# A change to a kernel

A Trainium2 kernel in raw Bass. Each change is traced through the code before it is run; then its result is given, and at the end why.

## The inputs

From the reference program:

~~~python
D_MODEL = 1024
BATCH = 1
SEQ = 512
DEPTH = 2
DEC_BATCH = 8
DEC_SEQ = 8
PAST_LEN = 4096
PAGE_SIZE = 128
EXPAND = 2
D_MIX = EXPAND * D_MODEL
HEAD_DIM = 64
H_A = D_MIX // (2 * HEAD_DIM)
H_B = D_MIX // (2 * HEAD_DIM)
H_KV_B = 2
R_B = H_B // H_KV_B
A_PATTERNS = ((128, 1), (512, 4), (2048, 16))
A_WINDOW = 2048
CMP_BLOCK = 32
CMP_HIDDEN = 128
SLC_BLOCK = 64
SLC_TOPN = 16
SLC_QBLOCK = 64
WIN_B = 512
WIN_QBLOCK = 128
C_DK = 128
C_DV = 128
H_C = D_MIX // C_DK
C_CHUNK = 64
N_EVEN = (DEPTH + 1) // 2
N_ODD = DEPTH // 2
ALPHA = (2 * DEPTH) ** 0.25
BETA = (8 * DEPTH) ** -0.25
SCALE = HEAD_DIM ** -0.5
LN_EPS = 1e-5
RMS_EPS = 1e-6
NEG = -1e30
FORCE = 1e4
AB_SIZES = (H_A * HEAD_DIM,) * 4 + (H_B * HEAD_DIM,) + (H_KV_B * HEAD_DIM,) * 6 + (H_B * HEAD_DIM, 3 * H_B)
AB_COLS = sum(AB_SIZES)
AB_OFFSETS = tuple(int(o) for o in np.cumsum(AB_SIZES)[:-1])
AB_VALUE_SLOTS = (2, 6, 8, 10)
kernel_name = 'hybrid_dilated_nsa_hgrn2_step'
~~~

The reference program's inputs, by name, type and shape:

~~~text
x_prompt: float32 [1, 512, 1024]
x_sample: float32 [8, 8, 1024]
cache_a_k: float32 [1, 8, 2048, 16, 64]
cache_a_v: float32 [1, 8, 2048, 16, 64]
cache_b_cmp_k: float32 [1, 320, 128, 2, 64]
cache_b_cmp_v: float32 [1, 320, 128, 2, 64]
cache_b_slc_k: float32 [1, 320, 128, 2, 64]
cache_b_slc_v: float32 [1, 320, 128, 2, 64]
cache_b_win_k: float32 [1, 8, 512, 2, 64]
cache_b_win_v: float32 [1, 8, 512, 2, 64]
state_c: float32 [1, 8, 16, 128, 128]
page_table: int32 [8, 32]
w_in_ab: float32 [1, 1024, 6960]
w_out_ab: float32 [1, 2048, 1024]
cmp_pe_k: float32 [1, 32, 64]
cmp_w1_k: float32 [1, 2048, 128]
cmp_w2_k: float32 [1, 128, 64]
cmp_pe_v: float32 [1, 32, 64]
cmp_w1_v: float32 [1, 2048, 128]
cmp_w2_v: float32 [1, 128, 64]
w_in_c: float32 [1, 1024, 8192]
c_norm_g: float32 [1, 2048]
w_out_c: float32 [1, 2048, 1024]
lb_param: float32 [2, 2048]
ln_g: float32 [2, 1024]
ln_b: float32 [2, 1024]
~~~

## The kernel

This version passes the check below. Parts that the changes do not touch are left out, as marked.

~~~python
from contextlib import ExitStack
import numpy as np
import concourse.bass as bass
from concourse import mybir
ALU = mybir.AluOpType
ACT = mybir.ActivationFunctionType
AX_X = mybir.AxisListType.X
F32 = mybir.dt.float32
I32 = mybir.dt.int32
U32 = mybir.dt.uint32
P = 128
D_MODEL = 1024
KD = D_MODEL // P
SEQ = 512
NB = 8
NT = 8
TS = NB * NT
TOK = SEQ + TS
TILES = SEQ // P
HD = 64
HA = 16
HB = 16
KVB = 2
RB = HB // KVB
# ... lines 25 to 28 left out
CB = 32
NBLK = PAST // CB
PBLK = SEQ // CB
NSEL = PAST // 64 + 1
CHID = 128
# ... lines 34 to 46 left out
    def __init__(self, eng, sem, start=0):
        self.eng, self.sem, self.start, self.steps = eng, sem, start, 0
# ... lines 49 to 53 left out
    kept, last = None, None
# ... lines 55 to 62 left out
        Space.last = self
        return self.stack.__exit__(*a)
    def clear_last(self, sp):
        for sem in Space.last.sems:
            sp.sem_clear(sem)
    def sb(self, name, shape, dt=F32):
        return self.stack.enter_context(self.nc.sbuf_tensor(f"{self.tag}_{name}", shape, dt))
    def bank(self, name, shape=(P, 512)):
        return self.stack.enter_context(self.nc.psum_tensor(f"{self.tag}_{name}", list(shape), F32))
    def sem(self, name):
        self.sems.append(self.sem_stack.enter_context(self.nc.semaphore(f"{self.tag}_{name}")))
        return self.sems[-1]
    def pool_dma_sem(self, name):
        return Space.kept.enter_context(self.nc.semaphore(f"{self.tag}_{name}"))
def turn_tokens(nc, rows, xT, ident, ident_in, page_loads, page_rows, ahead):
    with Space(nc, "t0") as s:
        x = s.sb("x", [P, TILES + 1, D_MODEL])
        turned = [s.bank(f"turned{b}", (P, 4, P)) for b in range(4)]
        x_ready = [s.sem(f"x_ready{m}") for m in range(TILES + 1)]
        turn_done, copied, ident_ready, pages_ready = (s.sem(n) for n in ("turn_done", "copied", "ident_ready", "pages_ready"))
# ... lines 83 to 120 left out
AB_UNITS = ([("b", KC, 408, 0, 0), ("b", KC + 408, 360, 0, 1)] + [("k", KA + 512 * i, 512, 0, i) for i in range(2)]
# ... lines 122 to 133 left out
def project_ab(nc, xT, main, main_in, w_in, z, qT, gT, kv, kv_b, sgl, cmp_weights, pe_bias, pTc, vd, zs, ident, d, moved):
    NU, HALF = len(AB_UNITS), SEQ // 2
    N_ROWS = sum(u[0] in "bk" for u in AB_UNITS)
# ... lines 137 to 160 left out
    stored = [Space.kept.enter_context(nc.semaphore(f"pab_stored{u}")) for u in range(2)]
# ... lines 162 to 167 left out
    with Space(nc, "pab") as s:
# ... lines 169 to 172 left out
        NCHUNK, HG = CB * HD // P, P // PBLK
        w1 = gT[0][:, 0:4, :].rearrange("p a (b n) -> p (a b) n", n=CHID)
        xc = gT[0][:, 4:8, :].rearrange("p a c -> p (a c)")[:, 0:2 * NCHUNK * (KVB * PBLK + 1)].rearrange("p (u k n) -> p u k n", u=2, k=NCHUNK)
        sc = gT[1][:, 0:2, :].rearrange("p a (b h n) -> p (a b) h n", b=2, h=HB)
        w2 = s.sb("second", [CHID, 3, HD])
# ... lines 178 to 184 left out
        turned, blocks_read, hid_done, h_ready, hid_read, m_done, kc_ready, vc_ready = (
            s.sem(n) for n in ("turned", "blocks_read", "hid_done", "h_ready", "hid_read", "m_done", "kc_ready", "vc_ready"))
# ... lines 187 to 191 left out
        def weights_in(engine, u):
            group = [x for x in range(u + 1) if (x >= N_ROWS) == (u >= N_ROWS) and x % 2 == u % 2]
            sem = slot_in[u % 2] if u >= N_ROWS else (main_in, other_in)[u % 2]
            engine.wait_ge(sem, 16 * sum(len(ab_loads(w_in, AB_UNITS[x], buffer(x)[0])) for x in group))
        with nc.Block() as block:
# ... lines 197 to 213 left out
            def _(pe):
# ... lines 215 to 281 left out
                def rows(u):
# ... lines 283 to 476 left out
            def _(pool):
                def load_first(u):
                    wa = cmp_weights[u][1]
# ... lines 480 to 482 left out
                for u in range(NU):
# ... lines 484 to 495 left out
                    if u == 0:
                        load_first(0)
                        for v, (pe, wa, wb) in enumerate(cmp_weights):
                            pool.dma_start(xc[:, v, :, KVB * PBLK:], pe.rearrange("e (k c) d -> (e c d) k", c=2).unsqueeze(2),
                                           allow_slow_non_contiguous=True).then_inc(cw_in, 16)
                            for side in range(2 - v):
                                pool.dma_start(w2[:, 2 * v + side, :], wb.rearrange("e h d -> (e h) d")).then_inc(cw_in, 16)
# ... lines 503 to 516 left out
        for c, width, sample, rows in samples:
# ... lines 518 to 520 left out
    def all_published(engine):
        engine.wait_ge(published, 16 * n_published)
    def rows_stored(engine):
        for u in (NU - 2, NU - 1):
            engine.wait_ge(stored[u % 2], z_count[u])
    return finish, all_published, rows_stored
class Norm:
# ... lines 528 to 534 left out
        self.bias = s.sb("bias", [P, D_MODEL])
# ... lines 536 to 538 left out
    def load(self, sp):
        sp.dma_start(self.gain[:, :], self.gain_row.broadcast_to([P, D_MODEL])).then_inc(self.gain_ready, 16)
        sp.dma_start(self.bias[:, :], self.bias_row.broadcast_to([P, D_MODEL])).then_inc(self.gain_ready, 16)
# ... lines 542 to 544 left out
        for half in range(2):
# ... lines 546 to 559 left out
def attend_prompt(nc, qT, gT, kv, kv_b, sgl, pTc, vd, ident, bias_p, out, finish, ahead):
    UNITS = [("A", p, p) for p in range(8)] + [(kind, r, 8 + r) for r in range(RB) for kind in "SW"]
    NU, NJ = len(UNITS), TILES * len(UNITS)
# ... lines 563 to 565 left out
    with Space(nc, "ap") as s:
        bias = [s.sb(f"bias{u}", [P, 2, SEQ]) for u in range(2)]
        kT_a = [s.sb(f"kTa{u}", [P, SEQ]) for u in range(2)]
        kT_b = {"S": s.sb("kTs", [P, SEQ]), "W": s.sb("kTw", [P, SEQ])}
# ... lines 570 to 573 left out
        bT = [s.bank(f"bT{h}") for h in range(2)]
# ... lines 575 to 601 left out
        with nc.Block() as block:
            @block.sync
            def _(sp):
# ... lines 605 to 607 left out
                for grp in range(16):
                    if grp >= 2:
                        sp.wait_ge(s_read, 8 * (grp - 1 if grp - 2 < 8 else 8 + 2 * (grp - 9)))
                    sp.dma_start(bias[grp % 2][:, :, :], bias_p[grp]).then_inc(bias_in[grp % 2], 16)
# ... lines 612 to 691 left out
            def _(act):
                for i in STEPS:
                    if 0 <= i - LAG < NJ:
# ... lines 695 to 699 left out
                        nc.scalar.copy(half_of(j, 0), bT[0][:, 0:cols].rearrange("p (b q) -> p b q", q=HD)).then_inc(t_read[0], 1)
# ... lines 701 to 708 left out
                    if ku is not None:
# ... lines 710 to 712 left out
                        nc.scalar.copy(keys_of(ku)[:, :], bT[0][:, :]).then_inc(t_read[0], 1)
# ... lines 714 to 716 left out
            def _(dve):
                for i in STEPS:
# ... lines 719 to 737 left out
                    if 0 <= i - LAG < NJ:
# ... lines 739 to 743 left out
                        nc.vector.tensor_copy(half_of(j, 1), bT[1][:, 0:cols].rearrange("p (b q) -> p b q", q=HD)).then_inc(t_read[1], 1)
# ... lines 745 to 771 left out
def merge(nc, h, z, o_a, o_cmp, o_slc, o_win, x_prompt, x_sample, w_out, ln_g, ln_b, x1, x1T, ident, arena, ahead_in, rows_stored, loads, next_weights, kept_rows, kept_in):
    n, rows = TS, slice(SEQ, TOK)
    with Space(nc, "mab") as s:
# ... lines 775 to 784 left out
        acc_s, turned = s.bank("acc_s"), [s.bank(f"turned{b}", (P, 4, P)) for b in range(3)]
        w_in = [s.sem(f"w_in{k}") for k in range(16)]
# ... lines 787 to 792 left out
        with nc.Block() as block:
            @block.sync
            def _(sp):
                for k in range(16):
                    if MERGE_W <= k < 8:
                        sp.dma_start(w[k], w_rows[k * P:(k + 1) * P, :]).then_inc(w_in[k], 16)
                    if k >= 8:
                        for g in range(KVB):
                            r = 1024 + 512 * g + 64 * (k - 8)
                            sp.dma_start(w[k][64 * g:64 * g + 64, :], w_rows[r:r + 64, :]).then_inc(w_in[k], 16)
                    if k >= MERGE_H:
                        sp.dma_start(hT[k], h[k]).then_inc(w_in[k], 16)
                    if k == 3:
# ... lines 806 to 809 left out
                        sp.dma_start(gl[:, :, :].rearrange("p a b -> p (a b)"), z[rows, GL:GL + 48]).then_inc(in_ready, 16)
# ... lines 811 to 826 left out
            def _(act):
# ... lines 828 to 830 left out
                for b in range(4):
                    act.wait_ge(turn_done, b + 1)
                    nc.scalar.copy(hs[:, 4 * b:4 * b + 4, :], turned[b % 3][:, :, 0:n]).then_inc(turn_copied, 1)
                def turn_in(i):
                    m = ORDER[i]
                    k = P if m < TILES else n
                    for half in range(2):
                        f = 4 + 2 * i + half
                        act.wait_ge(turn_done, f + 1)
                        nc.scalar.copy(x1T[:, 4 * half:4 * half + 4, m * P:m * P + k], turned[f % 3][:, :, 0:k]).then_inc(turn_copied, 1)
# ... lines 841 to 843 left out
                nc.scalar.copy(y2[:, :], acc_s[n:P, :]).then_inc(y2_ready, 1)
# ... lines 845 to 857 left out
            def _(dve):
# ... lines 859 to 871 left out
                for i, m in enumerate(ORDER):
# ... lines 873 to 878 left out
                    nc.vector.tensor_tensor(x1[0:k, m, :], norm.r[0:k, :], norm.bias[0:k, :], ALU.add).then_inc(normed, 1)
                    dve.wait_ge(normed, i + 1)
            @block.tensor
            def _(pe):
# ... lines 883 to 905 left out
                for k in range(16):
                    if k >= MERGE_H:
                        pe.wait_ge(w_in[k], 16 * ((0 if k < MERGE_W else 1 if k < 8 else 2) + 1))
# ... lines 909 to 945 left out
def attend_sample_a(nc, z, cache_k, cache_v, o, on, ident, consts, arena, ring_in, new_in_ring, next_rows, idx, spare_in):
    NP, NF, NK, RING = HA // 2, 5, 10, 13
    KEYS = NK * P + NT
    QUAD = 4 * NT
    (kc, kl), (vc, vl) = cache_parts(cache_k), cache_parts(cache_v)
    with Space(nc, "sa") as s:
# ... lines 952 to 957 left out
        kT_new = s.sb("kT_new", [P, NP, TS])
# ... lines 959 to 961 left out
        bias, own = s.sb("bias", [P, KEYS]), s.sb("own", [P, 4, HD])
        nmax3, nmax, den, rden = s.sb("nmax3", [P, 3]), s.sb("nmax", [P, 1]), s.sb("den", [P, 1]), s.sb("rden", [P, 1])
        wide = s.sb("wide", [P, 4, HD])
        bT = [s.bank(f"bT{w}") for w in range(4)]
# ... lines 966 to 968 left out
        new_in, copied = ([s.sem(f"{n}{u}") for u in range(2)] for n in ("new_in", "copied"))
        stored = [s.pool_dma_sem(f"stored{u}") for u in range(2)]
        bias_ready, zeroed, turned, scored, s_read, max_ready, exp_done = (
            s.sem(n) for n in ("bias_ready", "zeroed", "turned", "scored", "s_read", "max_ready", "exp_done"))
# ... lines 973 to 977 left out
        def freed(engine, at):
            b, n = parts[at]
            if n < NF:
                engine.wait_ge(turned, key_fill(b, n, 3) + 1)
            else:
                engine.wait_ge(weighed, NF * b + n - NF + 1)
# ... lines 984 to 987 left out
        def copies(n, e):
            return (n - e) // 2 + 1
        with nc.Block() as block:
            @block.sync
            def _(sp):
# ... lines 993 to 1007 left out
                sp.dma_start(bias[:, :], consts["bias_a_s"]).then_inc(bias_ready, 16)
# ... lines 1009 to 1024 left out
            def _(pool):
                for u in range(2):
                    for i in (2 + 2 * u, 3 + 2 * u):
                        freed(pool, max(at for at in range(len(parts)) if at % RING == i))
                    pool.indirect_dma_start(spare[u][:, :], None,
                                            next_rows[u].rearrange("e n (s c) g d -> (e n s) (c g d)", c=CB),
                                            bass.IndirectOffsetOnAxis(ap=idx[:, 0:1], axis=0)).then_inc(spare_in[u], 16)
            @block.tensor
            def _(pe):
                def bank_free(n):
                    if n >= 4:
                        pe.wait_ge(copied[n % 2], copies(n - 4, n % 2))
                    return bT[n % 4]
# ... lines 1038 to 1048 left out
                def scores(b, f):
                    for e in range(2):
                        pe.wait_ge(copied[e], copies(key_fill(b, f, 3), e))
                    if b >= 1 and f % 2 == 0:
                        pe.wait_ge(s_read, 3 * (b - 1) + f // 2 + 1)
                    for half in range(2):
                        for c in range(4):
                            j, rows = 2 * c + half, slice(QUAD * c, QUAD * (c + 1))
                            last = nc.tensor.matmul(bS[f // 2][rows, 2 * P * (f % 2):2 * P * (f % 2 + 1)], q_own[:, b, j, :],
                                                    kT[(NF * b + f) % 3][:, j, :], start=(half == 0), stop=(half == 1))
                    if f == NF - 1:
                        for half in range(2):
                            for c in range(4):
                                j, rows = 2 * c + half, slice(QUAD * c, QUAD * (c + 1))
                                last = nc.tensor.matmul(bS[2][rows, 2 * P:2 * P + NT], q_own[:, b, j, :],
                                                        kT_new[:, j, b * NT:(b + 1) * NT], start=(half == 0), stop=(half == 1))
# ... lines 1065 to 1074 left out
                def weigh(b):
                    for e in range(2):
                        pe.wait_ge(copied[e], copies(weight_fill(b, 2), e))
# ... lines 1078 to 1080 left out
                    for c in range(4):
                        rows, cols = slice(QUAD * c, QUAD * (c + 1)), slice(4 * HD * c, 4 * HD * (c + 1))
                        nc.tensor.matmul(bO[rows, 0:4 * HD], pT_new[:, rows], v_new[b % 2][:, cols], start=True, stop=False)
                    for f in range(NF):
                        at = place[b, NF + f]
                        pe.wait_ge(slot_in[at % RING], 16 * (at // RING) + 16)
                        for t in range(2):
                            for c in range(4):
                                rows, cols = slice(QUAD * c, QUAD * (c + 1)), slice(4 * HD * c, 4 * HD * (c + 1))
                                last = nc.tensor.matmul(bO[rows, 0:4 * HD], pT[:, 2 * f + t, rows], ring[at % RING][:, t, cols],
# ... lines 1091 to 1093 left out
                for n, x in enumerate((k_new, q)):
                    for j in range(NP):
                        last = nc.tensor.transpose(bT[n][:, j * TS:(j + 1) * TS], x[:, j * P:(j + 1) * P], ident[0:TS, 0:TS])
# ... lines 1097 to 1109 left out
            def copy_key(eng, copy, e, b, f):
                for i in range(4):
                    n = key_fill(b, f, i)
                    if n % 2 == e:
# ... lines 1114 to 1116 left out
                        copy(kT[(NF * b + f) % 3][:, 2 * i:2 * i + 2, :].rearrange("p j k -> p (j k)"), bT[n % 4][:, :]).then_inc(copied[e], 1)
            def copy_weights(eng, copy, e, b):
                for i in range(3):
                    n = weight_fill(b, i)
                    if n % 2 == e:
# ... lines 1122 to 1124 left out
                        count = min(4, NK - 4 * i)
                        last = copy(pT[:, 4 * i:4 * i + count, :].rearrange("p t c -> p (t c)"), bT[n % 4][:, 0:count * P])
                        if i == 2:
                            last = copy(pT_new[:, :], bT[n % 4][0:NT, 2 * P:3 * P])
                        last.then_inc(copied[e], 1)
            @block.scalar
            def _(act):
                act.wait_ge(turned, 1)
                nc.scalar.copy(kT_new[:, :, :].rearrange("p j t -> p (j t)"), bT[0][:, :]).then_inc(copied[0], 1)
                for b in range(NB + 1):
                    for f in range(NF):
                        if b < NB:
                            copy_key(act, nc.scalar.copy, 0, b, f)
                        if f == 1 and b >= 1:
                            act.wait_ge(max_ready, b)
                            nc.scalar.activation(sc[(b - 1) % 2][:, :], sc[(b - 1) % 2][:, :], ACT.Exp, bias=nmax[:, :], scale=-1.0,
                                                 accum_out=den[:, :]).then_inc(exp_done, 1)
                        if f == 2 and b >= 1:
                            copy_weights(act, nc.scalar.copy, 0, b - 1)
            @block.vector
            def _(dve):
                def add_bias(b, i):
                    c = slice(512 * i, min(512 * i + 512, KEYS))
# ... lines 1148 to 1150 left out
                    nc.vector.tensor_tensor_reduce(out=sc[b % 2][:, c], in0=bS[i][:, 0:c.stop - c.start], in1=bias[:, c], scale=-1.0,
# ... lines 1152 to 1166 left out
                for half in range(2):
                    for hh in range(2):
                        r, at = slice(HD * hh, HD * hh + HD), 2 * NT * half + NT * hh
                        to = q_own[r, :, :, at:at + NT].rearrange("p b (c s) t -> p b c s t", s=2)[:, :, :, half, :]
                        last = nc.vector.tensor_scalar(to, bT[1][r, :].rearrange("p (c s b t) -> p b c s t", s=2, b=NB, t=NT)[:, :, :, half, :],
                                                       SCALE, None, ALU.mult)
                last.then_inc(copied[1], 1)
                dve.wait_ge(bias_ready, 32)
                for b in range(NB + 1):
                    for f in range(NF):
                        if b < NB:
                            copy_key(dve, nc.vector.tensor_copy, 1, b, f)
                        if f == 2 and b < NB:
                            add_bias(b, 0)
                        if f == 4 and b < NB:
                            add_bias(b, 1)
                        if f == 0 and b >= 1:
                            add_bias(b - 1, 2)
                            dve.wait_ge(s_read, 3 * b)
                            if b >= 2:
                                dve.wait_ge(exp_done, b - 1)
                            nc.vector.tensor_reduce(nmax[:, :], nmax3[:, :], AX_X, ALU.min).then_inc(max_ready, 1)
                        if f == 2 and b >= 1:
                            copy_weights(dve, nc.vector.tensor_copy, 1, b - 1)
                        if f == 4 and b >= 1:
                            outputs(b - 1)
    def out_stored(sp):
        for u in range(2):
# ... lines 1195 to 1226 stand in the diff
                        for g in range(KVB):
                            sp.dma_start(q[:, :, g, :], z[SEQ:TOK, QB + g * RB * HD:QB + (g + 1) * RB * HD].rearrange("p (r d) -> p r d", r=RB)).then_inc(setup_in, 16)
                        for j, c in enumerate((KS, KW)):
                            sp.dma_start(k_old[:, j, :], z[SEQ:TOK, c:c + P]).then_inc(setup_in, 16)
                s.clear_last(sp)
                for to, what, sem in loads:
                    sp.dma_start(to, what).then_inc(sem, 16)
            @block.gpsimd
            def _(pool):
                def gather(i):
                    b, u = divmod(i, 2)
# ... lines 1238 to 1252 stand in the diff
                                                next_rows[u].rearrange("e n (s c) g d -> (e n s) (c g d)", c=CB),
                                                bass.IndirectOffsetOnAxis(ap=idx[:, 0:1], axis=0)).then_inc(first_in[u], 16)
            @block.tensor
            def _(pe):
# ... lines 1257 to 1281 stand in the diff
                    pe.wait_ge(h_ready, i + 1)
                    if i >= 2:
                        pe.wait_ge(m_read, i - 1)
                    if i % 2 == 0:
                        last = nc.tensor.matmul(bM[0][:, 0:KVB * P], w2[0][:, :, :].rearrange("p a d -> p (a d)"),
                                                h[0][:, :, :].rearrange("p g n -> p (g n)"), start=True, stop=True)
                    else:
                        for g in range(KVB):
                            last = nc.tensor.matmul(bM[1][:, g * HD:(g + 1) * HD], h[1][:, g, :], w2[1][:, 0, :], start=True, stop=True)
                    last.then_inc(m_done, 1)
                for f in range(FILLS):
                    fill(0, f)
                pe.wait_ge(setup_in, 16 * 4)
                for r in range(RB):
                    nc.tensor.transpose(bH[0][:, r * TS:(r + 1) * TS], q[:, r, :, :].rearrange("p g d -> p (g d)"), ident[0:TS, 0:TS])
                for j in range(2):
                    last = nc.tensor.transpose(bH[1][:, j * TS:(j + 1) * TS], k_old[:, j, :], ident[0:TS, 0:TS])
# ... lines 1299 to 1305 stand in the diff
                        hidden(i, f)
# ... lines 1307 to 1330 stand in the diff
                    b, u = divmod(i, 2)
                    dve.wait_ge(m_done, i + 1)
                    if u == 0:
                        for g in range(KVB):
                            r = slice(g * HD, (g + 1) * HD)
                            last = nc.vector.tensor_copy(kc[r, b, :], bM[0][r, g * P:(g + 1) * P])
                    else:
                        last = nc.vector.tensor_copy(vc[:, b, :], bM[1][:, 0:P])
                    last.then_inc(m_read, 1)
                def queries():
                    dve.wait_ge(setup, 1)
                    dve.wait_ge(zeroed, 1)
                    for g in range(KVB):
                        rows = slice(g * HD, (g + 1) * HD)
                        last = nc.vector.tensor_scalar(qd[rows, :, g, :, :], bH[0][rows, :].rearrange("p (r b t) -> p b r t", r=RB, b=NB),
                                                       SCALE, None, ALU.mult)
# ... lines 1347 to 1363 stand in the diff
    NOLD = NKT * P
    pool_rows = [p.rearrange("e n (s c) g d -> (e n s) (c g d)", c=CB) for p in pools]
    wk, wv = (c.rearrange("e b (p c) g d -> (e b) p c (g d)", c=4) for c in (win_k, win_v))
    with Space(nc, "sb") as s:
        xk, xv = ([x, y] for x, y in zip(first, second))
        xwk, xwv = ([s.sb(f"{n}{u}", [P, 4, P]) for u in range(2)] for n in ("xwk", "xwv"))
        v_new = [s.sb(f"v_new{u}", [NT, 2, P]) for u in range(2)]
        kT, kT_w = s.sb("kT", [P, NOLD]), s.sb("kT_w", [P, 4 * P])
        sc, sc_w, pc = s.sb("sc", [P, NOLD + NT]), s.sb("sc_w", [P, 4 * P + NT]), s.sb("pc", [P, P])
        pT = [s.sb(f"pT{u}", [P, 4, P]) for u in range(4)]
        pT_w, pT_n = s.sb("pT_w", [P, 4, P]), s.sb("pT_n", [NT, 2, P])
        pT_c = [s.sb(f"pT_c{u}", [P, P]) for u in range(3)]
        bd = [s.sb(f"bd{u}", [P, NKT, P]) for u in range(2)]
        base, slope_c, bias_new, bias_w, group = consts
        score, score2, top, carrier = s.sb("score", [P, NSEL]), s.sb("score2", [P, NSEL]), s.sb("top", [P, 8]), s.sb("carrier", [1, 4])
        drop = s.sb("drop", [P, NSEL - 1, 2])
        ad = s.sb("ad", [P, P])
        low, low_w, nmax, cmax = s.sb("low", [P, 9]), s.sb("low_w", [P, 2]), s.sb("nmax", [P, 2]), s.sb("cmax", [P, 1])
        den4, den, rden, cden = s.sb("den4", [P, 2, 4]), s.sb("den", [P, 2, 3]), s.sb("rden", [P, 3]), s.sb("cden", [P, 2])
        ob = [s.sb(f"ob{u}", [P, 3, HD]) for u in range(2)]
        bT, bS = [s.bank(f"bT{u}") for u in range(3)], [s.bank(f"bS{u}") for u in range(3)]
        bM, bO = s.bank("bM"), s.bank("bO")
        w_in, copied = ([s.sem(f"{n}{u}") for u in range(2)] for n in ("w_in", "copied"))
        stored = [s.pool_dma_sem(f"stored{u}") for u in range(2)]
        xk_in, xv_in = ([sem, s.pool_dma_sem(n)] for sem, n in zip(first_in, ("xk1_in", "xv1_in")))
        turned, scored, s_read, weighed, o_done, o_read = (
            s.sem(n) for n in ("turned", "scored", "s_read", "weighed", "o_done", "o_read"))
# ... lines 1391 to 1394 left out
        for b in range(-1, NB + 1):
            mine, before, after = 0 <= b < NB, b >= 1, b + 1 < NB
            for kind, j in (("K", 0), ("K", 1), ("K", 2), ("P", 0), ("K", 3), ("P", 1), ("K", 4), ("P", 2), ("K", 5), ("Pc", 0),
                            ("P", 3), ("K", 6), ("P", 4), ("K", 7), ("P", 5), ("W", 0), ("P", 6), ("P", 7), ("Pw", 0), ("Pn", 0)):
                if kind in "KW" and mine:
# ... lines 1400 to 1405 left out
        engine = [f[3] for f in fills]
        SCORES = (0, 1, 2, 3, 4, 5, 6, 7, "w", "n")
        def copies(n):
            return engine[n], sum(e == engine[n] for e in engine[:n + 1])
        def score_no(b, j):
            return len(SCORES) * b + SCORES.index(j)
        with nc.Block() as block:
            @block.sync
            def _(sp):
                def load(b):
# ... lines 1416 to 1418 left out
                    sp.dma_start(xwk[u][:, :, :], wk[b]).then_inc(w_in[u], 16)
                    sp.dma_start(xwv[u][:, :, :], wv[b]).then_inc(w_in[u], 16)
                    for j, c in enumerate((VS, VW)):
                        sp.dma_start(v_new[u][:, j, :], z[SEQ + b * NT:SEQ + (b + 1) * NT, c:c + P]).then_inc(w_in[u], 16)
# ... lines 1423 to 1437 left out
            def _(pool):
                def gather(b, x, rows, ready):
                    pool.indirect_dma_start(x[b % 2][:, :, :].rearrange("p c k -> p (c k)"), None, rows,
                                            bass.IndirectOffsetOnAxis(ap=idx[:, b:b + 1], axis=0)).then_inc(ready[b % 2], 16)
                pool.wait_ge(w_in[0], 64)
                for x, rows, ready in ((xk, pool_rows[0], xk_in), (xv, pool_rows[1], xv_in)):
                    gather(1, x, rows, ready)
# ... lines 1445 to 1457 left out
            def _(pe):
                def begin(n):
                    if n >= 3:
                        e, count = copies(n - 3)
                        pe.wait_ge(copied[e], count)
                    return bT[n % 3]
                def wait_copy(*fill):
                    e, count = copies(number[fill])
                    pe.wait_ge(copied[e], count)
                def own(b):
                    return qd[:, b, :, :, :].rearrange("p g r t -> p (g r t)")
                def blocks(b):
                    if b >= 1:
                        pe.wait_ge(sel_read, b)
                    nc.tensor.matmul(bM[:, 0:P], own(b), kc[:, b, :], start=True, stop=True).then_inc(c_done, 1)
                def groups(b):
                    pe.wait_ge(pc_ready, b + 1)
                    nc.tensor.matmul(bM[:, P:2 * P], group[:, :], pc[:, :], start=True, stop=True).then_inc(g_done, 1)
# ... lines 1476 to 1484 left out
                def window_keys(b):
                    pe.wait_ge(w_in[b % 2], 64 * (b // 2) + 64)
# ... lines 1487 to 1490 left out
                def scores(b, j):
# ... lines 1492 to 1495 left out
                    if j == "n":
                        for i in range(2):
                            last = nc.tensor.matmul(bank[:, i * NT:(i + 1) * NT], own(b), kT_new[:, i, b * NT:(b + 1) * NT], start=True, stop=True)
# ... lines 1499 to 1552 left out
                for b in range(-1, NB + 1):
                    mine, before, after = 0 <= b < NB, b >= 1, b + 1 < NB
# ... lines 1555 to 1582 left out
            def _(act):
                def copy(dst, *fill, rows=P, cols=4 * P):
                    n = number[fill]
                    act.wait_ge(turned, n + 1)
                    nc.scalar.copy(dst, bT[n % 3][0:rows, 0:cols]).then_inc(copied[0], 1)
# ... lines 1588 to 1595 left out
                def exp(b, i):
                    c = slice(1024 * i, 1024 * i + 1024 + (NT if i == 3 else 0))
                    nc.scalar.activation(sc[:, c], sc[:, c], ACT.Exp, bias=nmax[:, 0:1], scale=-1.0, accum_out=den4[:, b % 2, i:i + 1]).then_inc(exp_done, 1)
                for b in range(-1, NB + 1):
                    mine, before, after = 0 <= b < NB, b >= 1, b + 1 < NB
                    if after:
                        act.wait_ge(cmax_ready, b + 2)
                        nc.scalar.activation(pc[:, :], bM[:, 0:P], ACT.Exp, bias=cmax[:, :], accum_out=cden[:, 0:1]).then_inc(c_exp, 1)
# ... lines 1604 to 1623 left out
                    if before:
                        nc.scalar.activation(sc_w[:, :], sc_w[:, :], ACT.Exp, bias=nmax[:, 1:2], scale=-1.0, accum_out=den[:, (b - 1) % 2, 2:3]).then_inc(exp_done, 1)
# ... lines 1626 to 1639 left out
            def _(dve):
# ... lines 1641 to 1647 left out
                def copy_keys(b, j):
# ... lines 1649 to 1652 left out
                    nc.vector.tensor_copy(kT[:, 512 * j:512 * (j + 1)], bT[n % 3][:, :]).then_inc(copied[1], 1)
                def block_max(b):
                    dve.wait_ge(c_done, b + 1)
                    nc.vector.tensor_reduce(cmax[:, :], bM[:, 0:P], AX_X, ALU.max, negate=True).then_inc(cmax_ready, 1)
# ... lines 1657 to 1703 left out
                for b in range(-1, NB + 1):
                    mine, before, after = 0 <= b < NB, b >= 1, b + 1 < NB
# ... lines 1706 to 1737 left out
def recurrence(nc, xT, w_in, consts, const_ready, state0, state_p, state_s, oT, ident, moves, arena, ahead_in, next_weights, next_rows, next_in, bR, spare, spare_free):
# ... lines 1739 to 1742 left out
    with Space(nc, "rec") as s:
# ... lines 1744 to 1773 left out
        rows = [s.sb(f"rows{u}", [P, 2 * P]) for u in range(2)]
# ... lines 1775 to 1783 left out
        product_done, copied, added, summed, tokens = (s.sem(n) for n in ("product_done", "copied", "added", "summed", "tokens"))
# ... lines 1785 to 1791 left out
        turned, own_turned, pairs_done = (s.sem(n) for n in ("turned", "own_turned", "pairs_done"))
# ... lines 1793 to 1801 left out
        with nc.Block() as block:
# ... lines 1803 to 1837 left out
            def _(pe):
# ... lines 1839 to 1860 left out
                def forget_and_queries(h, side, pairs_before, updates_before):
# ... lines 1862 to 1872 left out
                    pe.wait_ge(copied, COPIES * h + 1)
# ... lines 1874 to 1881 left out
                    pe.wait_ge(copied, COPIES * h + 2)
# ... lines 1883 to 1886 left out
                def values_and_gates(h, outputs_before):
# ... lines 1888 to 1900 left out
                    pe.wait_ge(copied, COPIES * h + 3)
# ... lines 1902 to 1906 left out
                    pe.wait_ge(copied, COPIES * h + 4)
# ... lines 1908 to 1922 left out
                def pairs(h):
# ... lines 1924 to 1933 left out
                    nc.tensor.matmul(bX[0:TS, P:P + TS], k_near[:, SEQ:TOK], q_near[:, SEQ:TOK], start=True, stop=True).then_inc(own_turned, 1)
# ... lines 1935 to 1990 left out
                def squares(h):
# ... lines 1992 to 1994 left out
                    nc.tensor.matmul(bX[:, TS:2 * TS], ones[:, :], sq[:, SEQ:TOK], start=True, stop=True).then_inc(ms_done, 1)
# ... lines 1996 to 2031 left out
            def _(act):
# ... lines 2033 to 2036 left out
                def gates(h):
                    act.wait_ge(added, ADDS * (h + 1))
                    nc.scalar.activation(gg[h % 2][:, 0:SEQ], gg[h % 2][:, 0:SEQ], ACT.Silu)
                    nc.scalar.activation(gg[h % 2][:, SEQ:TOK], side[h % 2][:, 2 * TS:3 * TS], ACT.Silu).then_inc(g_ready, 1)
                def copy(h, n, to):
                    act.wait_ge(product_done, PRODUCTS * h + (1, 3, 9, 11)[n])
                    nc.scalar.copy(to, bR[0][:, 0:SEQ // 2]).then_inc(copied, 1)
                for h in range(HC + 1):
# ... lines 2045 to 2047 left out
                    if before:
# ... lines 2049 to 2051 left out
                        nc.scalar.copy(rows[h % 2][:, :], bS[:, 0:2 * P]).then_inc(rows_ready, 1)
                    if behind:
# ... lines 2054 to 2056 left out
                        nc.scalar.copy(v[:, :, :].rearrange("p m v -> p (m v)"), bO[:, :]).then_inc(v_read, 1)
                    if before:
# ... lines 2059 to 2062 left out
                        nc.scalar.copy(side[h % 2][:, :], bS[:, TS:4 * TS]).then_inc(side_read, 1)
                        act.wait_ge(side_read, h + 1)
                        nc.scalar.activation(sf[:, SEQ:TOK], side[h % 2][:, 0:TS], ACT.Exp, scale=-1.0).then_inc(sf_ready, 1)
# ... lines 2066 to 2068 left out
                    if behind:
                        act.wait_ge(turned, h)
                        nc.scalar.copy(kT[:, :, :].rearrange("p m k -> p (m k)"), bU[:, :]).then_inc(kT_ready, 1)
# ... lines 2072 to 2327 left out
def project_out(nc, oT, w_out, x1, kept_rows, ln_g, ln_b, y_rows, ahead, begun, all_stored):
    AHEAD = len(ahead)
    n = TS
    with Space(nc, "out") as s:
# ... lines 2332 to 2336 left out
        w_in = [s.sem(f"w_in{k}") for k in range(16)]
        y_done, ys_done, y2_ready, normed, stored, dve_line, x_in = (
# ... lines 2339 to 2415 left out
    for src, dst, rows in ((d["cache_a_k"], d["out4"], WIN_A), (d["cache_a_v"], d["out5"], WIN_A),
                           (d["cache_b_win_k"], d["out16"], WIN_B), (d["cache_b_win_v"], d["out17"], WIN_B)):
# ... lines 2418 to 2420 left out
def build(nc, d):
    with ExitStack() as top:
        Space.kept, Space.last = top, None
        def keep(stack, name, shape, dt=F32):
            return stack.enter_context(nc.sbuf_tensor(name, shape, dt))
        def sem(name):
            return top.enter_context(nc.semaphore(name))
        arena = [keep(top, f"arena{i}", [P, 4 * D_MODEL]) for i in range(3)]
        ahead = arena[0]
        ident = keep(top, "ident", [P, P])
        pe_bias = [keep(top, f"pe_bias{u}", [P, 1]) for u in range(2)]
# ... lines 2432 to 2440 left out
        with ExitStack() as s:
# ... lines 2442 to 2449 left out
            with ExitStack() as s2:
                xT, main = keep(s2, "xT", [P, KD, TOK]), keep(s2, "pab_w", [P, 7 * D_MODEL])
# ... lines 2452 to 2457 left out
            def load_keys(sp):
                all_published(sp)
                z_stored(sp)
                kc, kl = cache_parts(d["cache_a_k"])
# ... lines 2462 to 2471 left out
        with ExitStack() as s:
# ... lines 2473 to 2477 left out
            kc, vc = (keep(s, n, [P, NB, P]) for n in ("kc", "vc"))
            first = [keep(s, f"first_{n}", [P, CB, P]) for n in "kv"]
            first_in, sb_const_ready = [sem(f"first_{n}_in") for n in "kv"], sem("sb_const_ready")
            qd, kT_new = keep(s, "qd", [P, NB, KVB, RB, NT]), keep(s, "kT_new", [P, 2, TS])
# ... lines 2482 to 2581 left out
~~~

## The check

Each version is built for the chip and then run in the instruction-level simulator with its race detector on. The run must end, and the outputs must be finite and agree with the reference within bounds. A version can fail by a data race, a semaphore race, a deadlock, NaN or inf, wrong values, a read of memory that it has not written, or a refusal by the build. The simulator fills memory that was never written with NaN and refuses most reads of bytes that still belong to an earlier tile.

## Change 1, to the kernel above

~~~diff
--- before.py
+++ after.py
@@ -1195,32 +1195,26 @@
             sp.wait_ge(stored[u], 16 * (NB // 2))
     return out_stored
 def compress_sample(nc, z, pools, idx, weights, pe_bias, x, x_in, kc, vc, next_rows, first, first_in, qd, kT_new, loads, ident):
-    NCHUNK, NU, FILLS = CB * HD // P, 2 * NB, 8
-    ON_ACT = (2, 4, 6)
+    NU, FILLS, EACH = 2 * NB, 4, 8
     pool_rows = [p.rearrange("e n (s c) g d -> (e n s) (c g d)", c=CB) for p in pools]
     with Space(nc, "cmp") as s:
         q = s.sb("q", [TS, RB, KVB, HD])
         k_old = s.sb("k_old", [TS, 2, P])
-        xg = [s.sb(f"xg{u}", [P, KVB, CB * HD]) for u in range(2)]
-        xT = [s.sb(f"xT{u}", [P, NCHUNK, KVB, P]) for u in range(2)]
-        w1 = [s.sb(f"w1{u}", [P, NCHUNK, CHID]) for u in range(2)]
+        xT = [s.sb(f"xT{u}", [P, CB, P]) for u in range(2)]
+        w1 = [s.sb(f"w1{u}", [P, CB, CHID]) for u in range(2)]
         w2 = [s.sb(f"w2{u}", [CHID, 2, HD]) for u in range(2)]
         h = [s.sb(f"h{u}", [CHID, KVB, P]) for u in range(2)]
-        bT, bH, bM = [s.bank(f"bT{u}") for u in range(4)], [s.bank(f"bH{u}") for u in range(2)], [s.bank(f"bM{u}") for u in range(2)]
-        w_in, grouped, copied = ([s.sem(f"{n}{u}") for u in range(2)] for n in ("w_in", "grouped", "copied"))
-        turned, h_done, h_ready, m_done, m_read = (s.sem(n) for n in ("turned", "h_done", "h_ready", "m_done", "m_read"))
+        bT = [[s.bank(f"bT{u}{half}") for half in range(2)] for u in range(2)]
+        bH, bM = [s.bank(f"bH{g}") for g in range(KVB)], [s.bank(f"bM{u}") for u in range(2)]
+        w_in, turned, copied = ([s.sem(f"{n}{u}") for u in range(2)] for n in ("w_in", "turned", "copied"))
+        h_done, h_ready, m_done, m_read = (s.sem(n) for n in ("h_done", "h_ready", "m_done", "m_read"))
         setup_in, setup, zeroed = (s.sem(n) for n in ("setup_in", "setup", "zeroed"))
-        def copies(i, f):
-            mine = [e for e in range(FILLS) if (e in ON_ACT) == (f in ON_ACT)]
-            return int(f not in ON_ACT), len(mine) * i + mine.index(f) + 1
-        def group(engine, i, g):
-            b, u = divmod(i, 2)
-            return engine.tensor_copy(xg[u][:, g, :].rearrange("p (c d) -> p c d", c=CB), x[u][:, :, g * HD:(g + 1) * HD]).then_inc(grouped[u], 1)
         with nc.Block() as block:
             @block.sync
             def _(sp):
                 for u, (_, wa, wb) in enumerate(weights):
-                    sp.dma_start(w1[u][:, :, :], wa.rearrange("e (k p) n -> p (e k) n", p=P)).then_inc(w_in[u], 16)
+                    for g in range(KVB):
+                        sp.dma_start(w1[u][g * HD:(g + 1) * HD, :, :], wa.rearrange("e (c d) n -> d (e c) n", d=HD)).then_inc(w_in[u], 16)
                     for side in range(2):
                         sp.dma_start(w2[u][:, side, :], wb.rearrange("e h d -> (e h) d")).then_inc(w_in[u], 16)
                     if u == 0:
@@ -1238,15 +1232,10 @@
                     pool.indirect_dma_start(x[u][:, :, :].rearrange("p c k -> p (c k)"), None, pool_rows[u],
                                             bass.IndirectOffsetOnAxis(ap=idx[:, b:b + 1], axis=0)).then_inc(x_in[u], 16)
                 for i in range(NU):
-                    b, u = divmod(i, 2)
-                    pool.wait_ge(x_in[u], 16 * b + 16)
-                    if i >= 2:
-                        pool.wait_ge(turned, FILLS * (i - 1))
-                    group(nc.gpsimd, i, 0)
-                    if i >= 2:
-                        group(nc.gpsimd, i, 1)
+                    u = i % 2
+                    for half in range(2):
+                        pool.wait_ge(turned[half], FILLS * (i + 1))
                     if i + 2 < NU:
-                        pool.wait_ge(grouped[u], 2 * b + 2)
                         gather(i + 2)
                     else:
                         pool.indirect_dma_start(first[u][:, :, :].rearrange("p c k -> p (c k)"), None,
@@ -1257,25 +1246,29 @@
                 def fill(i, f):
                     b, u = divmod(i, 2)
                     if f == 0:
-                        pe.wait_ge(grouped[u], 2 * b + 2)
+                        pe.wait_ge(x_in[u], 16 * b + 16)
                     n = FILLS * i + f
-                    if n >= 4:
-                        e, count = copies(*divmod(n - 4, FILLS))
-                        pe.wait_ge(copied[e], count)
-                    for j in range(4):
-                        k, g = 2 * f + j // 2, j % 2
-                        last = nc.tensor.transpose(bT[f % 4][:, j * P:(j + 1) * P], xg[u][:, g, k * P:(k + 1) * P], ident[:, :])
-                    last.then_inc(turned, 1)
+                    for half in range(2):
+                        if n >= 2:
+                            pe.wait_ge(copied[half], n - 1)
+                    for j in range(EACH):
+                        for half in range(2):
+                            r = slice(HD * half, HD * half + HD)
+                            last = nc.tensor.transpose(bT[f % 2][half][:, j * HD:(j + 1) * HD], x[u][r, EACH * f + j, :], ident[r, r])
+                            if j == EACH - 1:
+                                last.then_inc(turned[half], 1)
                 def hidden(i, f):
-                    e, count = copies(i, f)
-                    pe.wait_ge(copied[e], count)
+                    for half in range(2):
+                        pe.wait_ge(copied[half], FILLS * i + f + 1)
                     if f == 0 and i >= 2:
                         pe.wait_ge(h_ready, i - 1)
-                    if f == 0 and i < 2:
-                        pe.wait_ge(setup, 2 + i)
-                    for k in (2 * f, 2 * f + 1):
-                        last = nc.tensor.matmul(bH[i % 2][:, 0:KVB * P], w1[i % 2][:, k, :], xT[i % 2][:, k, :, :].rearrange("p g n -> p (g n)"),
-                                                start=(k == 0), stop=(k == NCHUNK - 1))
+                    if f == 0 and i == 0:
+                        pe.wait_ge(setup, 3)
+                    for c in range(EACH * f, EACH * f + EACH):
+                        for g in range(KVB):
+                            r = slice(HD * g, HD * g + HD)
+                            last = nc.tensor.matmul(bH[g][:, P * (i % 2):P * (i % 2) + P], w1[i % 2][r, c, :], xT[i % 2][r, c, :],
+                                                    start=(c == 0), stop=(c == CB - 1))
                     if f == FILLS - 1:
                         last.then_inc(h_done, 1)
                 def out(i):
@@ -1299,7 +1292,7 @@
                 last.then_inc(setup, 1)
                 for i in range(NU):
                     if i < 2:
-                        pe.wait_ge(w_in[i], 48)
+                        pe.wait_ge(w_in[i], 64)
                     for f in range(FILLS):
                         if i + 1 < NU:
                             fill(i + 1, f)
@@ -1307,24 +1300,26 @@
                         if f == 1 and i >= 1:
                             out(i - 1)
                 out(NU - 1)
-            def turn_in(engine, copy, i, f):
-                e, count = copies(i, f)
-                engine.wait_ge(turned, FILLS * i + f + 1)
+            def turn_in(engine, copy, i, f, half):
+                engine.wait_ge(turned[half], FILLS * i + f + 1)
                 if i >= 2:
                     engine.wait_ge(h_done, i - 1)
-                copy(xT[i % 2][:, 2 * f:2 * f + 2, :, :].rearrange("p k g n -> p (k g n)"), bT[f % 4][:, :]).then_inc(copied[e], 1)
+                copy(xT[i % 2][:, EACH * f:EACH * f + EACH, HD * half:HD * half + HD],
+                     bT[f % 2][half][:, :].rearrange("p (c n) -> p c n", n=HD)).then_inc(copied[half], 1)
             @block.scalar
             def _(act):
                 for i in range(NU + 1):
                     if i < NU:
-                        for f in ON_ACT:
-                            turn_in(act, nc.scalar.copy, i, f)
+                        for f in range(FILLS):
+                            turn_in(act, nc.scalar.copy, i, f, 0)
                     if i >= 1:
                         act.wait_ge(h_done, i)
                         if i >= 3:
                             act.wait_ge(m_done, i - 2)
-                        nc.scalar.activation(h[(i - 1) % 2][:, :, :].rearrange("p g n -> p (g n)"), bH[(i - 1) % 2][:, 0:KVB * P], ACT.Silu,
-                                             bias=pe_bias[(i - 1) % 2][:, :]).then_inc(h_ready, 1)
+                        for g in range(KVB):
+                            last = nc.scalar.activation(h[(i - 1) % 2][:, g, :], bH[g][:, P * ((i - 1) % 2):P * ((i - 1) % 2) + P], ACT.Silu,
+                                                        bias=pe_bias[(i - 1) % 2][:, :])
+                        last.then_inc(h_ready, 1)
             @block.vector
             def _(dve):
                 def result(i):
@@ -1347,17 +1342,14 @@
                     last.then_inc(setup, 1)
                     nc.vector.tensor_copy(kT_new[:, :, :].rearrange("p j t -> p (j t)"), bH[1][:, 0:2 * TS]).then_inc(setup, 1)
                 for i in range(NU + 2):
-                    if i < 2:
-                        dve.wait_ge(x_in[i], 16)
-                        group(nc.vector, i, 1)
                     if i == 0:
                         nc.vector.memset(qd[:, :, :, :, :], 0.0).then_inc(zeroed, 1)
                     if i == 1:
                         queries()
                     for f in range(FILLS):
-                        if i < NU and f not in ON_ACT:
-                            turn_in(dve, nc.vector.tensor_copy, i, f)
-                        if f == 3 and i >= 2:
+                        if i < NU:
+                            turn_in(dve, nc.vector.tensor_copy, i, f, 1)
+                        if f == 1 and i >= 2:
                             result(i - 2)
 def attend_sample_b(nc, z, pools, idx, win_k, win_v, first, first_in, second, kc, vc, qd, kT_new, consts, const_ready, o_cmp, o_slc, o_win, ident, ahead):
     NKT, TC, GONE = CB, 8, -2e4
~~~

### Trace

1. The hunks in order.
   - Setup: `FILLS` goes 8→4 and `EACH = 8`. `xg`, `grouped`, `copies` and `group` go. `xT`/`w1` become [P, 32, 128]. `bT` becomes 2×2 banks, `bH[g]` is now per KV head, and `turned`/`copied` are per half.
   - sync: `w1` arrives in two DMAs per u, on partitions 0–63 and 64–127.
   - gpsimd: the grouping copies go; the gather waits `turned[0]` and `turned[1]`.
   - tensor: `fill` transposes `x[u][r, c, :]` directly. `hidden` accumulates into `bH[g][:, P*(i%2):...]`. The setup wait becomes 3.
   - tensor: the `w_in` wait goes 48→64.
   - scalar: copies half 0 of every fill, then two activations per item from `bH[0]` and `bH[1]`.
   - vector: copies half 1; `result` moves to f == 1.

2. Space. Banks: `bT` 4 + `bH` 2 + `bM` 2 = 8, as before. Per partition, `xT` and `w1` keep 16 KiB a buffer, and `xg` (2×16 KiB) is gone. No growth.

3. Weights. Rows (c d), 2048 of them, go to `"d (e c) n"`, giving 64 partitions × 32 × 128 with n contiguous; the same goes to both heads' partitions. Four DMAs of 16 per `w_in[u]` make 64, and `pe.wait_ge(w_in[i], 64)` asks for exactly all of them.

4. Transposes. Input `x[u][r, c, :]` is [64, 128], identity `ident[r, r]` is 64×64 on the same start partition (0 or 64), and output is [128, 64]. Eight of 64 columns fill 512 fp32, one bank. The two halves sit on different row tiles. Could they meet in one bank, which the Trainium skill's PSUM page forbids to different row tiles? They write `bT[f%2][0]` and `bT[f%2][1]`, separate banks. Likewise the two g matmuls, on rows 0–63 and 64–127, write `bH[0]` and `bH[1]`. That suspicion closes.

5. `bT` reuse. Fill n reuses the bank of n−2 and waits `copied[half] >= n - 1`, i.e. fills 0..n−2 copied. n=2 waits 1; n=4 waits 3; the last, n=63, waits 62. Half 0 is copied only by ScalarE and half 1 only by VectorE, so each counter has one writer.

6. `x[u]` reuse. PE waits `x_in[u] >= 16*b+16` at f == 0. The gather of i+2 waits both `turned` at 4(i+1), whose increments sit on the j = 7 transposes of each half; matmuls complete in program order. The removed `x_in` wait on gpsimd is covered, since `turned` follows PE's wait. Trip i=0 waits 4; i=13 waits 56 and gathers 15; i=14 and 15 wait 60 and 64, then load `first`.

7. `xT` reuse. `turn_in` for i ≥ 2 waits `h_done >= i-1`, so the matmuls of item i−2 have finished. Both halves write disjoint columns, and `hidden` waits both `copied` at 4i+f+1. Every byte of the 8 blocks is written before it is read.

8. Setup through `bH`. Queries occupy all 512 columns of `bH[0]`, and old keys sit in `bH[1]`. Item 0 now touches both banks, and `setup >= 3` follows the PE, query and key-copy increments. Can it deadlock? VectorE reaches `queries()` at i=1 after four turn-ins of item 0. PE has issued those fills and the setup transposes by then, and `fill(1,0)` and needs only `copied` 3. It closes.

9. Steady-state deadlock check, i=5. `fill(6,1)` needs `copied` 24, all of item 5. `out(4)` needs activation 4, which needs `h_done` 5 (hidden 4 finished) and `m_done` 3. `fill(6,2)` needs `copied` 25: ScalarE gets there after activation 4, VectorE after its i=5 work. `result(4)` sits on VectorE's trip 6 after `turn_in(6,1)`, and PE issues `out(4)` after `hidden(5,1)`. No cycle. The last `out(15)` follows activation 15 at ScalarE's trip 16.

10. `h` and `bM`. `last.then_inc(h_ready, 1)` is on the second activation; ScalarE is strict FIFO, so the first is covered. Overwriting `h[(i-1)%2]` waits `m_done >= i-2`, i.e. `out(i-3)`. `bM` is guarded by `m_read` as before.

11. `bH` between items. Before, item i used bank `bH[i%2]`, so reader and writer of neighbouring items were in different banks. Now both parities are columns 0–127 and 128–255 of the same `bH[g]`. Does the start flag of item i spoil item i−1? It clears bits, not data, and item i−1 has finished accumulating, so the values stand.

12. Is ScalarE's read of item i−1 ordered with PE's writes of item i in that bank? PE's guard is `if f == 0 and i >= 2: pe.wait_ge(h_ready, i - 1)`, which covers items 0..i−2 only; for i = 1 there is no such wait. Take i=1. Activation 0 reads `bH[0][:, 0:128]` and `bH[1][:, 0:128]` after `h_done >= 1`. PE, right after the matmul that raises `h_done` to 1, runs `fill(2,0)` and then `hidden(1,0)`, writing `bH[g][:, 128:256]`.

13. Could another wait order them indirectly? `fill(2,0)` is n=8 and waits `copied` ≥ 7; `hidden(1,0)` waits 5. ScalarE's increments 5–8 are `turn_in(1, 0..3, 0)`, all placed before activation 0. `fill(2,1)` waits 8, still before it, and `hidden(1,1)` waits 6. The first PE waits past activation 0 are in `out(0)`, which waits `h_ready` 1 after `hidden(1,1)`, and `fill(2,2)`, which waits `copied` 9. So `hidden(1,0)` and `hidden(1,1)`, 32 matmuls in all, have no order with activation 0.

14. The middle trip i=8: `h_ready >= 7` covers item 6, while activation 7 reads the other columns of the same banks; `copied` 35 and 36 precede it on ScalarE. The last, i=15, is the same with activation 14, and no fill remains there at all. So the open pair recurs in every trip from 1 to 15.

15. Does disjointness of columns help? The Trainium skill's PSUM page says a TensorE write and a ScalarE read in one bank × quadrant collide even on disjoint columns, and that the guard must be by bank and quadrant. All 128 output partitions are written and read, so all four quadrants are shared. In time, `fill(2,0)`'s 16 transposes stand between, so the two may miss each other in one run; that is luck rather than an order.

16. Weighing. Shapes, counts, slot reuse and progress close, and the arithmetic would be right. The one fault is the unordered PSUM bank sharing of `bH[g]` between `hidden(i, 0..1)` and activation i−1, first met at i=1. A detector that goes by ordering reports it as a data race by bank conflict. The remaining doubt is whether it goes by bytes or by actual overlap.

Verdict before the run: it fails with a data race (chance of passing: 25 in 100).

### Result

The version failed with a data race.

~~~text
PsumBankConflict: PSUM bank conflict (core 0): Activation READ(cmp_bH0) and the earlier PE WRITE(cmp_bH0) both use PSUM bank 4, partitions 0-31, and nothing orders them: the earlier instruction is PE instruction #4651 and engine Activation is only synchronized with PE instructions through #4630.
Prior Instruction I-10620 :  PE Matmult out=[dt.float32@cmp_bH0_set+128:[[512, 128], [1, 128]]] in=[dt.float32@cmp_xT1_set+256:[[4096, 64], [1, 128]], dt.float32@cmp_w11_set+256:[[4096, 64], [1, 128]]] start_tensor_calc=False stop_tensor_calc=False tile_size=(64, 128) tile_position=(0, 0) 
Current Instruction I-12784 : ACT Activation wait:S[cmp_h_done]>=1 out=[dt.float32@cmp_h0_set:[[256, 128], [1, 128]]] in=[dt.float32@cmp_bH0_set:[[512, 128], [1, 128]], dt.float32@pe_bias0_set:[[1, 128], [1, 1]], 1, 0] func=ActivationFunctionType.Silu 
~~~

## Trying a fix

Step 12 found this. PE #4630 is the matmul raising `h_done` to 1; sixteen transposes of `fill(2,0)` follow, and #4651 is the c=2, g=0 matmul of `hidden(1,0)`, in `cmp_bH0`. Activation 0 reads that bank. PE must wait `h_ready >= i` before item i.

~~~diff
--- before.py
+++ after.py
@@ -1261,6 +1261,6 @@
                     for half in range(2):
                         pe.wait_ge(copied[half], FILLS * i + f + 1)
-                    if f == 0 and i >= 2:
-                        pe.wait_ge(h_ready, i - 1)
+                    if f == 0 and i >= 1:
+                        pe.wait_ge(h_ready, i)
                     if f == 0 and i == 0:
                         pe.wait_ge(setup, 3)
~~~

Both activations of item i-1 now precede every matmul of item i in `bH[0]` and `bH[1]`. The new risk is deadlock. Activation i-1 needs copies of item i, whose fills PE issued in trip i-1, `h_done` i, and `m_done` i-2 from `out(i-3)`; all lie before the new wait. No bank is added. A second fault hidden behind the first, likely in left-out lines, is the remaining doubt. Chance of passing: 88 in 100.

The patched version passed the check.

The pass confirms that `h_ready >= i` supplies the missing order without deadlock; nothing was run on a chip. It cures the fault, giving up the overlap of activation i−1 with `hidden(i, 0..1)` and keeping the change. "PE must wait" is too strong: a bank per parity and head would also do, but `bT` 4, `bH` 4 and `bM` 2 make ten, so two would have to be freed.

## Why change 1 failed

The Trainium skill's PSUM page decides the case: a TensorE write and a ScalarE read must be ordered by bank × quadrant, whatever the columns. Before the change `bH[i % 2]` kept neighbouring items in different banks, so a guard reaching back two items was enough.

On a chip (not run), an overlap would raise PSUM_COLLISION and mostly give the reader wrong data, by the PSUM page.

The trace in hindsight. The forecast was right. Steps 12 and 13 decided it, and step 15's bank rule made disjoint columns irrelevant.

Step 8 overstates one fact: "PE has issued those fills and the setup transposes by then". Four VectorE turn-ins imply only `turned[1]` at 4; the setup transposes come after `pe.wait_ge(setup_in, 16 * 4)`, and `dve.wait_ge(setup, 1)` supplies the order. Its conclusion, no deadlock, stands. Step 2 is wrong about `w1`: it was [P, 16, 128], 8 KiB a buffer, and becomes 16 KiB; `xT` does keep its 16 KiB. The two `w1` buffers add 16 KiB while `xg` frees 32 KiB, so its conclusion, no growth, stands.

The first result settles step 16's doubt as to bytes: disjoint columns are reported, for want of order. The patched version passed with the same columns and the order added.

To carry over. When a change packs alternating buffers into different columns of one PSUM bank, recheck every guard written for a two-item distance: where the writer of item i and the reader of item i−1 are on different engines and share a quadrant of that bank, the two must now be ordered as well. Here that was done by making the writer wait for the reader.
